# A change to a kernel

A Trainium2 kernel in Tile for eight cores. Each change is traced through the code before it is run; then its result is given, and at the end why.

## The inputs

From the reference program:

~~~python
D_MODEL = 1024
BATCH = 1
SEQ = 256
DEPTH = 2
CHUNK = 64
QBLK = 128
EPS = 1e-6
A_HEADS = 8
A_HEAD_DIM = 64
A_WIDTH = A_HEADS * A_HEAD_DIM
A_DECAY_LORA = 64
A_AAA_LORA = 64
A_GATE_LORA = 128
A_GN_EPS = 64e-5
A_DECAY_SCALE = 0.6065306597126334
A_SHIFT_COLS = 3 * A_WIDTH + A_DECAY_LORA + A_AAA_LORA + A_GATE_LORA
A_SPLIT_POINTS = (A_WIDTH, 2 * A_WIDTH, 3 * A_WIDTH, 3 * A_WIDTH + A_DECAY_LORA,
                  3 * A_WIDTH + A_DECAY_LORA + A_AAA_LORA)
B_HEADS = 8
B_HEAD_DIM = 64
B_WIDTH = B_HEADS * B_HEAD_DIM
C_HEADS = 4
C_QK_DIM = 64
C_V_DIM = 2 * C_QK_DIM
C_QK_COLS = C_HEADS * 2 * C_QK_DIM
C_WIDTH = C_HEADS * C_V_DIM
ROPE_THETA = 500000.0
C_ROT_DIMS = C_QK_DIM // 4
N_BRANCHES = 3
D_FF = 2816
CONV_WIDTH = 3
GROUP_POINTS = (A_SHIFT_COLS,
                A_SHIFT_COLS + 3 * B_WIDTH,
                A_SHIFT_COLS + 3 * B_WIDTH + 2 * C_QK_COLS + C_WIDTH)
IN_COLS = GROUP_POINTS[2] + N_BRANCHES * D_MODEL
def setup_float32(seed: int = 0) -> dict:
    key = jax.random.key(0)
    ks = iter(jax.random.split(key, 40))
    nrm = lambda shape, scale: scale * jax.random.normal(next(ks), shape, jnp.float32)
    L, D = DEPTH, D_MODEL
    return {
        'x': nrm((BATCH, SEQ, D), 1.0),
        'norm_mix_g': 1.0 + nrm((L, D), 0.02),
        'norm_ffn_g': 1.0 + nrm((L, D), 0.02),
        'w_in': nrm((L, D, IN_COLS), D ** -0.5),
        'rwkv_mu': jax.random.uniform(next(ks), (L, A_SHIFT_COLS), jnp.float32),
        'rwkv_w0': nrm((L, A_WIDTH), 0.5),
        'rwkv_w_up': nrm((L, A_DECAY_LORA, A_WIDTH), 0.5 * A_DECAY_LORA ** -0.5),
        'rwkv_a0': nrm((L, A_WIDTH), 0.5),
        'rwkv_a_up': nrm((L, A_AAA_LORA, A_WIDTH), 0.5 * A_AAA_LORA ** -0.5),
        'rwkv_g_up': nrm((L, A_GATE_LORA, A_WIDTH), A_GATE_LORA ** -0.5),
        'rwkv_k_k': 0.85 + nrm((L, A_WIDTH), 0.05),
        'rwkv_k_a': 1.0 + nrm((L, A_WIDTH), 0.05),
        'rwkv_r_k': nrm((L, A_HEADS, A_HEAD_DIM), 0.1),
        'rwkv_ln_w': 1.0 + nrm((L, A_WIDTH), 0.02),
        'rwkv_ln_b': nrm((L, A_WIDTH), 0.02),
        'diff_lambda': nrm((L, 4, C_QK_DIM), 0.1),
        'diff_subln_g': 1.0 + nrm((L, C_V_DIM), 0.02),
        'w_branch_a': nrm((L, A_WIDTH, D), A_WIDTH ** -0.5),
        'w_branch_b': nrm((L, B_WIDTH, D), B_WIDTH ** -0.5),
        'w_branch_c': nrm((L, C_WIDTH, D), C_WIDTH ** -0.5),
        'w_out': nrm((L, D, D), D ** -0.5),
        'ffn_w_up': nrm((L, D, 2 * D_FF), D ** -0.5),
        'ffn_conv_w': nrm((L, CONV_WIDTH, 2 * D_FF), CONV_WIDTH ** -0.5),
        'ffn_conv_b': nrm((L, 2 * D_FF), 0.02),
        'ffn_w_down': nrm((L, D_FF, D), D_FF ** -0.5),
        'norm_final_g': 1.0 + nrm((D,), 0.02),
    }
def setup_float32(seed=0):
    import zlib
    import numpy as np
    out = dict(_drawn_inputs(seed))
    spreads = {}
    factors = {'norm_ffn_g': 2.879,
     'rwkv_k_k': 8.0,
     'rwkv_ln_w': 7.148,
     'rwkv_ln_b': 6.401,
     'diff_lambda': 5.249,
     'diff_subln_g': 4.801,
     'ffn_conv_b': 2.954,
     'norm_final_g': 2.794}
    for name, (base, spread) in spreads.items():
        noise = np.random.default_rng([zlib.crc32(name.encode()), seed]).standard_normal(out[name].shape)
        drawn = base * np.exp(spread * noise) if base else spread * noise
        out[name] = __import__('jax').numpy.asarray(drawn.astype(out[name].dtype))
    for name, factor in factors.items():
        out[name] = (out[name] * factor).astype(out[name].dtype)
    return out
def setup_inputs():
    return {k: jnp.asarray(v).astype(jnp.bfloat16) for k, v in setup_float32(0).items()}
~~~

## The kernel

This version passes the check below. Parts that the changes do not touch are left out, as marked.

~~~python
import math
import numpy as np
import ml_dtypes
import concourse.bass as bass
from concourse import mybir
F32 = mybir.dt.float32
BF = mybir.dt.bfloat16
ACTF = mybir.ActivationFunctionType
ALU = mybir.AluOpType
AX = mybir.AxisListType
ALL = ("core_a", "core_b", "hbm")
L = 2
DBG = False
KAP = 0.6065306597126334 / 2.0
# ... lines 15 to 24 left out
def _consts():
    i = np.arange(128)
    eye = (i[:, None] == i[None, :]).astype(np.float32)
    ge = (i[:, None] >= i[None, :]).astype(np.float32)
# ... lines 29 to 31 left out
    mid = (i <= 63).astype(np.float32)[:, None]
    cum = np.concatenate([le - mid, lt - mid], axis=1)
    rope = np.zeros((128, 128), np.float32)
    for m in range(2):
        for d in range(8):
            rope[m * 64 + d + 8, m * 64 + d] = -1.0
            rope[m * 64 + d, m * 64 + d + 8] = 1.0
    inv = 500000.0 ** (-np.arange(0, 16, 2, dtype=np.float32) / 16.0)
    ang = np.arange(256, dtype=np.float32)[None, :] * inv[:, None].astype(np.float32)
    cs = np.ones((128, 256), np.float32)
    sn = np.zeros((128, 256), np.float32)
    for m in range(2):
# ... lines 44 to 50 stand in the diff
    c = 0
    for n, a in parts:
        off[n] = (c, a.shape[1])
        c += a.shape[1]
    tab = np.concatenate([a for _, a in parts], axis=1).astype(ml_dtypes.bfloat16)
    per = []
    for r in range(8):
        h = r % 2
        tq = h * 128 + i
        sk = np.arange(256)
        msk = np.where((sk[None, :] // 64) <= (tq[:, None] // 64), 0.0, NEG)
        per.append(np.concatenate([msk, cs[:, h * 128:h * 128 + 128], sn[:, h * 128:h * 128 + 128]], axis=1))
    per = np.stack(per).astype(ml_dtypes.bfloat16)
    return off, tab, per
def kernel(tc, ins, outs):
    nc = tc.nc
    from contextlib import ExitStack
    with ExitStack() as es:
        sb = es.enter_context(tc.sbuf_pool(name="sb", bufs=1))
        pp = es.enter_context(tc.psum_pool(name="pp", bufs=1))
        _body(tc, nc, ins, outs[0], sb, pp, es)
def _body(tc, nc, ins, out, sb, pp, es):
    V, S, G, T, SP = nc.vector, nc.scalar, nc.gpsimd, nc.tensor, nc.sync
    off, tab_np, per_np = _consts()
    tab_d = nc.inline_tensor(tab_np, name="ctab")
    per_d = nc.inline_tensor(per_np, name="cper")
# ... lines 77 to 83 stand in the diff
          "ra": 2, "rb": 2, "ro": 2}
    def sbt(shape, dt, name):
        cnt[0] += 1
        nb = int(np.prod(shape[1:])) * (4 if dt == F32 else 2)
        if name in ("xt", "xg0", "xsc", "of"):
            return sb.tile(shape, dt, name=f"{name}_{cnt[0]}", tag="big", bufs=3)
        if inlayer[0]:
            return sb.tile(shape, dt, name=f"{name}_{cnt[0]}", tag=name, bufs=NB.get(name, 1))
        return sb.tile(shape, dt, name=f"{name}_{cnt[0]}")
    BANKS = {"pj": 2, "pa": 2, "px": 2, "pb": 2}
    def ps(tag, shape=None, dt=F32):
        cnt[0] += 1
        shape = shape or [128, 256]
        full = [128, 512] if dt == F32 else [128, 1024]
        t = pp.tile(full, dt, name=f"{tag}_{cnt[0]}", tag=tag, bufs=BANKS[tag])
        n = int(np.prod(shape[1:]))
        v = t[0:shape[0], 0:n]
        if len(shape) == 3:
            v = v.rearrange("p (a b) -> p a b", a=shape[1])
        return v
    def mm(o, l, r, start, stop, **kw):
        T.matmul(o, lhsT=l, rhs=r, start=start, stop=stop, **kw)
    NT = tab_np.shape[1]
    eye = sbt([128, 128], BF, "eye")
# ... lines 108 to 110 left out
    per = sbt([128, 512], BF, "per")
    def C(n):
        o, w = off[n]
        return tab[:, o:o + w]
# ... lines 115 to 127 left out
        "gc": (1280, 128, 6912, 128),
    }
    class W:
        pass
    ws = []
# ... lines 133 to 139 stand in the diff
        w.up = sbt([128, 8, 704], BF, f"up{l}")
        w.dn = sbt([128, 3, 8, 128], BF, f"dn{l}")
        ws.append(w)
    FT = [(0, 128), (128, 128), (256, 96)]
    def load_win(l, names):
        src = ins["w_in"][l]
        for n in names:
            c, wd, base, mul = groups[n]
            if mul is None:
                sl = src[:, base:base + wd]
            elif mul == "c":
                sl = src[:, bass.ds(chead * 128 + base, wd)]
            else:
                sl = src[:, bass.ds(pid * mul + base, wd)]
            SP.dma_start(out=ws[l].win[:, :, c:c + wd], in_=sl.rearrange("(k p) c -> p k c", p=128))
# ... lines 155 to 163 stand in the diff
            SP.dma_start(out=ws[l].up[:, :, 352 * g:352 * g + 352],
                         in_=ins["ffn_w_up"][l][:, bass.ds(pid * 352 + 2816 * g, 352)].rearrange("(k p) c -> p k c", p=128))
    def load_dn(l):
        for t, (fo, fw) in enumerate(FT):
            SP.dma_start(out=ws[l].dn[0:fw, t, :, :],
                         in_=ins["ffn_w_down"][l].rearrange("(r q) c -> q r c", r=8)[fo:fo + fw])
# ... lines 170 to 179 stand in the diff
    SP.dma_start(out=eye[:], in_=tab_d[:, 0:128])
    for tb in range(2):
        SP.dma_start(out=xt[:, tb, :], in_=ins["x"][0, tb * 128:(tb + 1) * 128, :])
    Q = S
    Q.dma_start(out=prow[0:8, :], in_=ins["norm_mix_g"][0].rearrange("(k p) -> k p", p=128))
    for l in range(L):
        Q.dma_start(out=prow[14 + 2 * l:16 + 2 * l, :], in_=ins["rwkv_mu"][l, 1536:1792].rearrange("(w c) -> w c", w=2))
    G.dma_start(out=p64[:, 0:192].rearrange("l (g c) -> l g c", g=3),
                in_=ins["rwkv_mu"][:, 0:1536].rearrange("l (g c) -> l g c", g=3)[:, :, bass.ds(gpid * 64, 64)])
    G.dma_start(out=prow[8:9, :], in_=ins["norm_mix_g"][1:2, bass.ds(gpid * 128, 128)])
    for i, n in enumerate(("rwkv_a0", "rwkv_k_k", "rwkv_k_a")):
# ... lines 191 to 199 stand in the diff
    G.dma_start(out=gup[:], in_=ins["rwkv_g_up"][:, :, :].rearrange("l p c -> p l c"))
    G.dma_start(out=lnw[:].rearrange("p l c -> p (l c)"), in_=ins["rwkv_ln_w"][:, :].rearrange("l c -> (l c)").partition_broadcast(128))
    G.dma_start(out=lnb[:].rearrange("p l c -> p (l c)"), in_=ins["rwkv_ln_b"][:, :].rearrange("l c -> (l c)").partition_broadcast(128))
    G.dma_start(out=dlam[:].rearrange("p l a c -> p (l a c)"), in_=ins["diff_lambda"][:, :, :].rearrange("l a c -> (l a c)").partition_broadcast(128))
    G.dma_start(out=crow[0:6, :].rearrange("r (g c) -> r g c", g=2),
                in_=ins["ffn_conv_w"][:, :, :].rearrange("l j (g c) -> (l j) g c", g=2)[:, :, bass.ds(gpid * 352, 352)])
    G.dma_start(out=crow[6:8, :].rearrange("r (g c) -> r g c", g=2),
                in_=ins["ffn_conv_b"][:, :].rearrange("l (g c) -> l g c", g=2)[:, :, bass.ds(gpid * 352, 352)])
    SP.dma_start(out=tab[:], in_=tab_d[:, :])
    SP.dma_start(out=xsl[:], in_=ins["x"][0, :, bass.ds(pid * 128, 128)].rearrange("(b p) d -> p b d", p=128))
    load_win(0, ("qb", "kb", "vb", "cq", "ck", "cv"))
    SP.dma_start(out=per[:], in_=per_d[bass.ds(pid, 1), :, :].rearrange("o p c -> (o p) c"))
# ... lines 212 to 216 left out
    G.memset(mhalf[:], -0.5)
    onesf = sbt([128, 128], F32, "onesf")
    V.memset(onesf[:], 1.0)
    zb = sbt([128, 1], F32, "zb")
    mixbuf = [sbt([128, 257], BF, f"mixbuf{i}") for i in range(4)]
    for b in mixbuf:
        V.memset(b[:, 0:1], 0.0)
# ... lines 224 to 234 stand in the diff
        dests.append(exs[n][:])
    exs["F0"], exs["F1"] = exs["BC"], exs["M"]
    cc = es.enter_context(tc.collective(replica_groups=[list(range(8))], shared_outs=dests, sems=10 * L))
    semi = [0]
    def bcast(n, src, l):
# ... lines 240 to 242 left out
        inc = cc.remote_dma_broadcast_einops(dst, src, remote_sem=s, repeat="R p f -> S p R f")
        cc.wait_inc(s, inc, acquire=[dst])
        if DBG:
            d = nc.dram_tensor(f"dbg_ex{n}{l}", list(dst.shape), F32 if n[0] == "S" else BF)
# ... lines 247 to 251 left out
    ppr = ps("pa", [128, 8], BF)
# ... lines 253 to 258 left out
        S.activation(out=junk[:], in_=xt[:, tb, :], func=ACTF.Square, accum_out=ss0[:, tb:tb + 1])
    for k in range(8):
        p = ps(("px", "pb")[k % 2], [128, 256], BF)
# ... lines 262 to 269 left out
        V.tensor_scalar(out=ve[:], in0=ss, scalar1=1.0 / 1024.0, scalar2=1e-6, op0=ALU.mult, op1=ALU.add)
        vr = sbt([128, 2], F32, "vr0")
        G.tensor_tensor(out=vr[:], in0=ve[:], in1=mhalf[:], op=ALU.pow)
        return vr
    def bc_rs(vr, name):
# ... lines 275 to 277 left out
        p = ps("pb")
        mm(p, onesf[:], dgr[:].rearrange("p a b -> p (a b)"), True, True)
        rs = sbt([128, 256], F32, name)
# ... lines 281 to 284 left out
    rs = bc_rs(vr, "rs")
    inlayer[0] = False
    p64c = sbt([128, 12], F32, "p64c")
    pp2 = ps("pa", [128, 12], BF)
# ... lines 289 to 294 left out
    ppr2 = ps("pa", [128, 18], BF)
    tr_small(ppr2, prow[:, :], 18)
    V.tensor_copy(pcol[:, 8:18], ppr2[:, 8:18])
    vmu, a0, k_k, k_a, r_k = [(lambda i: (lambda l: p64c[0:64, i + l:i + l + 1]))(i) for i in (2, 4, 6, 8, 10)]
    der = sbt([64, 5, L], F32, "der")
    V.tensor_scalar(out=der[:, 0, :], in0=p64c[0:64, 6:8], scalar1=-1.0, scalar2=None, op0=ALU.mult)
    V.tensor_scalar(out=der[:, 1, :], in0=p64c[0:64, 6:8], scalar1=0.5, scalar2=None, op0=ALU.mult)
    V.tensor_scalar(out=der[:, 2, :], in0=p64c[0:64, 4:6], scalar1=0.5, scalar2=None, op0=ALU.mult)
    V.tensor_scalar(out=der[:, 3, :], in0=p64c[0:64, 8:10], scalar1=0.5, scalar2=None, op0=ALU.mult)
    V.tensor_scalar(out=der[:, 4, :], in0=p64c[0:64, 8:10], scalar1=-0.5, scalar2=1.0, op0=ALU.mult, op1=ALU.add)
    mus = sbt([128, L, 4, 2], F32, "mus")
    for l in range(L):
        V.tensor_copy(mus[:, l, 0, 0:1], pcol[:, 14 + 2 * l:15 + 2 * l])
        V.tensor_copy(mus[:, l, 3, 0:1], pcol[:, 15 + 2 * l:16 + 2 * l])
        V.tensor_copy(mus[:, l, 1, 0:1], p64c[:, l:l + 1])
        V.tensor_copy(mus[0:64, l, 2, 0:1], p64c[0:64, 2 + l:3 + l])
    for l in range(L):
        for i in (0, 1, 3):
# ... lines 313 to 326 stand in the diff
        xs = sbt([128, 256], F32, "xs")
        p = ps("pb", [128, 256], BF)
        for tb in range(2):
            T.transpose(p[:, tb * 128:(tb + 1) * 128], xsl[:, tb, :], eye[:])
        S.copy(xs[:], p)
        guh = sbt([128, L, 64], BF, "guh")
        G.tensor_scalar(out=guh[:], in0=gup[:], scalar1=0.5, scalar2=None, op0=ALU.mult)
        gfh = sbt([128, L], F32, "gfh")
        G.tensor_scalar(out=gfh[:], in0=pcol[:, 9:11], scalar1=0.5, scalar2=None, op0=ALU.mult)
        cw = sbt([128, 6, 8], F32, "cw")
        pc = ps("pb", [128, 6, 8], BF)
# ... lines 338 to 344 left out
        for l in range(L):
            linit = 0.8 - 0.6 * float(np.exp(-0.3 * l))
            pr = sbt([128, 2, 64], F32, "pr")
            G.tensor_tensor(out=pr[:], in0=dlam[:, l, 0:4:2, :], in1=dlam[:, l, 1:4:2, :], op=ALU.mult)
            sm = sbt([128, 2], F32, "sm")
            V.tensor_reduce(out=sm[:], in_=pr[:], axis=AX.X, op=ALU.add)
            ex = sbt([128, 2], F32, "ex")
            S.activation(out=ex[:], in_=sm[:], func=ACTF.Exp)
            lm = sbt([128, 1], F32, f"nlam{l}")
            V.tensor_tensor(out=lm[:], in0=ex[:, 1:2], in1=ex[:, 0:1], op=ALU.subtract)
            V.tensor_scalar(out=lm[:], in0=lm[:], scalar1=-linit, scalar2=None, op0=ALU.add)
            nlam.append(lm)
            sg = sbt([128, 1], F32, f"sg{l}")
# ... lines 358 to 363 stand in the diff
    for l in range(L):
        w = ws[l]
        def proj(c, wd, pt, rhs):
            for k in range(8):
                mm(pt, w.win[:, k, c:c + wd], rhs[:, k, :], k == 0, k == 7)
        if l > 0:
            pass
        def mixin(idx, c, n):
            pt = ps("pj", [n, 256])
# ... lines 373 to 410 stand in the diff
        fd0 = sbt([64, 1], F32, "fd0")
# ... lines 412 to 449 stand in the diff
            par = PAR[:, c, :, :].rearrange("p a t -> p (a t)")
            p1 = ps("pa")
# ... lines 452 to 514 stand in the diff
        V.tensor_copy(U1[:], X[1][:, 0:64])
        po = [ps("px", [128, 64]), ps("pa", [128, 64])]
        mm(po[0], LMK[0][:, 128:256], vt[:, 0, :], True, False)
        mm(po[0], LMB[0][:, 128:256], U0[:], False, True)
# ... lines 519 to 533 stand in the diff
        for c in range(2):
            mm(pg[:, c, 0:64], sgt[:, c * 128:(c + 1) * 128], guh[:, l, :], True, False)
            mm(pg[:, c, 0:64], C("ones"), guh[:, l, :], False, True)
            mm(pg[:, c, 64:65], rkk[:, c * 128:(c + 1) * 128], C("ones")[0:64, 0:1], True, True)
        gb_ = sbt([128, 2, 66], F32, "gb")
        S.copy(gb_[:, :, 0:65], pg[:, :, 0:65])
        w1 = sbt([128, 2, 64], F32, "w1")
        b1_ = sbt([128, 2, 64], F32, "b1")
        G.tensor_tensor(out=w1[:], in0=gb_[:, :, 0:64], in1=lnw[:, l, :].unsqueeze(1).to_broadcast([128, 2, 64]), op=ALU.mult)
        for c in range(2):
            V.scalar_tensor_tensor(out=b1_[:, c, :], in0=vt[:, c, :], scalar=gb_[:, c, 64:65], in1=lnb[:, l, :], op0=ALU.mult, op1=ALU.add)
        b2_ = sbt([128, 2, 64], F32, "b2")
        G.tensor_tensor(out=b2_[:], in0=b1_[:], in1=gb_[:, :, 0:64], op=ALU.mult)
# ... lines 547 to 552 left out
        V.tensor_scalar(out=ve[:], in0=mv[:, :, 1], scalar1=64e-5, scalar2=None, op0=ALU.add)
        vrg = sbt([128, 2], F32, "vr")
        G.tensor_tensor(out=vrg[:], in0=ve[:], in1=mhalf[:, 0:2], op=ALU.pow)
        y = sbt([128, 2, 64], BF, "y")
        t1 = sbt([128, 2, 64], F32, "t1")
        for c in range(2):
# ... lines 559 to 593 stand in the diff
            for k in range(8):
                mm(pvv, xsc[:, k, c * 128:(c + 1) * 128], w.win[:, k, 832:1024], k == 0, k == 7)
            S.copy(vbc[:, c, :], pvv)
        es_, sums = [], sbt([128, 2], F32, "sums")
        nm = sbt([128, 2], F32, "nm")
# ... lines 599 to 605 stand in the diff
            S.activation(out=e_[:], in_=pc_, func=ACTF.Exp, scale=0.125, bias=nm[:, m:m + 1], accum_out=sums[:, m:m + 1])
            es_.append(e_)
        rc = sbt([128, 1], F32, "rc")
# ... lines 609 to 614 stand in the diff
        for c in range(2):
            T.transpose(pat[:, c, :], At[:, c * 128:(c + 1) * 128], eye[:])
        ATs = sbt([128, 2, 128], BF, "ATs")
        S.copy(ATs[:], pat)
        poc = ps("pb", [128, 128])
# ... lines 620 to 623 left out
        S.activation(out=osq[:], in_=poc, func=ACTF.Square, scale=128.0 ** -0.5, accum_out=ms[:])
        s2 = sbt([128, 1], F32, "s2")
        V.scalar_tensor_tensor(out=s2[:], in0=sums[:, 0:1], scalar=1e-6, in1=sums[:, 0:1], op0=ALU.mult, op1=ALU.mult)
        V.tensor_tensor(out=s2[:], in0=s2[:], in1=ms[:], op=ALU.add)
        vsr = sbt([128, 1], F32, "vsr")
        G.tensor_tensor(out=vsr[:], in0=s2[:], in1=mhalf[:, 0:1], op=ALU.pow)
        oy = sbt([128, 128], BF, "oy")
        S.activation(out=oy[:], in_=poc, func=ACTF.Copy, scale=vsr[:])
        pyc = ps("pb", [128, 128], BF)
# ... lines 633 to 655 stand in the diff
        mm(pob[64:128, :], vbc[:, 1, 0:64], AB[:, 1, :], False, True)
        V.tensor_copy(payb[:, 128:256], pob)
        exBC = bcast("BC", payb[:], l)
        exA = bcast("A", payA[:], l)
        gts = []
        for gi in range(3):
            pgt = ps("pj")
            proj(1024 + gi * 128, 128, pgt, xsc)
            gt_ = sbt([128, 256], BF, "gt")
            S.activation(out=gt_[:], in_=pgt, func=ACTF.Tanh, scale=0.5)
            gts.append(gt_)
# ... lines 667 to 673 left out
        G.tensor_scalar(out=xsg[:], in0=xs[:], scalar1=pcol[:, 9 + l:10 + l], scalar2=None, op0=ALU.mult)
        pmC = ps("px")
        for h in range(4):
            mm(pmC.rearrange("p (a t) -> p a t", a=2), w.wc[:, h, :], exBC[:, 2 * h:2 * h + 2, 0:128], h == 0, h == 3)
        mC = sbt([128, 256], F32, "mC")
        V.scalar_tensor_tensor(out=mC[:], in0=gts[2][:], scalar=1.0, in1=pmC, op0=ALU.add, op1=ALU.mult)
        mB = sbt([128, 256], F32, "mB")
        for i in range(2):
            pmB = ps("pb", [128, 128])
            for h in range(8):
# ... lines 684 to 703 stand in the diff
            sqs = sbt([128, 256], BF, "sqs")
            S.activation(out=sqs[:], in_=xsv, func=ACTF.Square)
            pst = ps("pb", [128, 2])
            for tb in range(2):
                mm(pst[:, tb:tb + 1], sqs[:, tb * 128:(tb + 1) * 128], C("ones")[:, 0:1], True, True)
# ... lines 709 to 712 left out
            V.tensor_reduce(out=ss[:], in_=st_[:].rearrange("p r t -> p t r"), axis=AX.X, op=ALU.add)
            return make_rs(ss[:])
        vr1 = stats(xs1[:], "S1")
        rs1 = bc_rs(vr1, "rs")
        gn = pcol[:, 8:9] if l + 1 < L else pcol[:, 11:12]
# ... lines 718 to 737 stand in the diff
                V.tensor_tensor(out=ub[0:fw, 2:258], in0=pu[0:fw, :], in1=rs1[0:fw, :], op=ALU.mult)
            pcv = []
            for gi in range(2):
                ub = ubuf[gi * 3 + t]
                pc2 = ps("pa")
# ... lines 743 to 746 left out
            S.activation(out=sl_[0:fw, :], in_=pcv[0][0:fw, :], func=ACTF.Silu, bias=cw[0:fw, t, 6 + l:7 + l])
            act = sbt([128, 256], BF, f"act{t}")
            V.scalar_tensor_tensor(out=act[0:fw, :], in0=pcv[1][0:fw, :], scalar=cw[0:fw, 3 + t, 6 + l:7 + l], in1=sl_[0:fw, :],
                                   op0=ALU.add, op1=ALU.mult)
# ... lines 751 to 759 stand in the diff
        if l + 1 < L:
# ... lines 761 to 775 stand in the diff
            load_dn(l + 1)
    of = sbt([128, 2, 1024], BF, "of")
    for tb in range(2):
        p = ps("pa", [128, 8, 128], BF)
        for k in range(8):
            T.transpose(p[:, k, :], x2[:, k, tb * 128:(tb + 1) * 128], eye[:])
        V.tensor_scalar(out=of[:, tb, 0:512], in0=p.rearrange("p a b -> p (a b)")[:, 0:512], scalar1=vr[:, tb:tb + 1], scalar2=None, op0=ALU.mult)
        S.activation(out=of[:, tb, 512:1024], in_=p.rearrange("p a b -> p (a b)")[:, 512:1024], func=ACTF.Copy, scale=vr[:, tb:tb + 1])
        SP.dma_start(out=out[0, tb * 128:(tb + 1) * 128, :], in_=of[:, tb, :])
~~~

## The check

Each version is built for the chip and then run in the instruction-level simulator with its race detector on. The run must end, and the outputs must be finite and agree with the reference within bounds. A version can fail by a data race, a semaphore race, a deadlock, NaN or inf, wrong values, a read of memory that it has not written, or a refusal by the build. The simulator fills memory that was never written with NaN and refuses most reads of bytes that still belong to an earlier tile. Tile gives a tile its slot at its first write; tiles of one tag take their slots in the order in which the code first writes them, while other ready work may be reordered; a deadlock over slots is found when the kernel is built.

## Change 1, to the kernel above

~~~diff
--- before.py
+++ after.py
@@ -44,7 +44,7 @@
         for b in range(2):
             cs[m * 64 + b * 8:m * 64 + b * 8 + 8] = np.cos(ang)
             sn[m * 64 + b * 8:m * 64 + b * 8 + 8] = np.sin(ang)
-    parts = [("eye", eye), ("ones", np.ones((128, 128), np.float32)), ("ntri", -ge), ("nones", -np.ones((128, 128), np.float32)),
+    parts = [("eye", eye), ("ones", np.ones((128, 128), np.float32)), ("ntri", -8.0 * ge), ("nones", -8.0 * np.ones((128, 128), np.float32)),
              ("cum", cum), ("negb", np.concatenate([NEG * (1.0 - lt), NEG * (1.0 - lt), np.zeros((128, 128), np.float32)], axis=1)), ("rope", rope), ("cos", cs), ("sin", sn),
              ("mar", np.concatenate([lt, le], axis=1)), ("ml", gt)]
     off = {}
@@ -77,7 +77,7 @@
     pid = SP.partition_id()
     gpid = G.partition_id()
     chead = pid // 2
-    vhalf = V.partition_id() % 2
+    thalf = T.partition_id() % 2
     cnt = [0]
     inlayer = [False]
     NB = {"nq": 4, "xb": 4, "lc": 2, "LMB": 2, "LMK": 2, "gt": 3, "e": 2, "sl": 2, "xs": 2, "xsg": 2, "stp": 2, "dgr": 1,
@@ -133,7 +133,7 @@
     for l in range(L):
         w = W()
         w.win = sbt([128, 8, 1408], BF, f"win{l}")
-        w.wa = sbt([64, 8, 128], BF, f"wa{l}")
+        w.wa = sbt([128, 8, 128], BF, f"wa{l}")
         w.wb = sbt([128, 8, 128], BF, f"wb{l}")
         w.wc = sbt([128, 4, 128], BF, f"wc{l}")
         w.wo = sbt([128, 8, 128], BF, f"wo{l}")
@@ -155,9 +155,9 @@
     def load_br(l):
         w = ws[l]
         SP.dma_start(out=w.wc[:], in_=ins["w_branch_c"][l].rearrange("(h p) c -> p h c", p=128))
-        for i in range(2):
-            SP.dma_start(out=w.wb[64 * i:64 * i + 64, :, :], in_=ins["w_branch_b"][l].rearrange("(h p) c -> p h c", p=64))
-        SP.dma_start(out=w.wa[:], in_=ins["w_branch_a"][l].rearrange("(h p) c -> p h c", p=64))
+        for n, t in (("w_branch_b", w.wb), ("w_branch_a", w.wa)):
+            for i in range(2):
+                SP.dma_start(out=t[64 * i:64 * i + 64, :, :], in_=ins[n][l].rearrange("(h p) c -> p h c", p=64))
         SP.dma_start(out=w.wo[:], in_=ins["w_out"][l].rearrange("(h p) c -> p h c", p=128))
     def load_up(l):
         for g in range(2):
@@ -170,10 +170,10 @@
     prow = sbt([18, 128], BF, "prow")
     p64 = sbt([2, 448], BF, "p64")
     crow = sbt([8, 704], BF, "crow")
-    wup = sbt([64, L, 64], BF, "wup")
+    wup = sbt([128, L, 64], BF, "wup")
+    V.memset(wup[:], 0.0)
     aup = sbt([128, L, 64], BF, "aup")
     gup = sbt([128, L, 64], BF, "gup")
-    w0r = sbt([1, L, 64], BF, "w0r")
     lnw = sbt([128, L, 64], BF, "lnw")
     lnb = sbt([128, L, 64], BF, "lnb")
     dlam = sbt([128, L, 4, 64], BF, "dlam")
@@ -191,9 +191,9 @@
         Q.dma_start(out=p64[:, 192 + 64 * i:256 + 64 * i], in_=ins[n][:, :])
     Q.dma_start(out=p64[:, 384:448], in_=ins["rwkv_r_k"][:, 0, :])
     load_win(0, ("dd", "k", "r", "v"))
-    Q.dma_start(out=wup[:], in_=ins["rwkv_w_up"][:, :, :].rearrange("l p c -> p l c"))
+    Q.dma_start(out=wup[0:64, :, :], in_=ins["rwkv_w_up"][:, :, :].rearrange("l p c -> p l c"))
     Q.dma_start(out=aup[64:128, :, :], in_=ins["rwkv_a_up"][:, :, :].rearrange("l p c -> p l c"))
-    Q.dma_start(out=w0r[:], in_=ins["rwkv_w0"][:, :].rearrange("(o l) c -> o l c", o=1))
+    Q.dma_start(out=wup[64:65, :, :], in_=ins["rwkv_w0"][:, :].rearrange("(o l) c -> o l c", o=1))
     Q.dma_start(out=prow[9:11, :], in_=ins["norm_ffn_g"][:, :])
     Q.dma_start(out=prow[11:12, :], in_=ins["norm_final_g"][:].rearrange("(o c) -> o c", o=1))
     Q.dma_start(out=prow[12:14, :], in_=ins["diff_subln_g"][:, :])
@@ -224,11 +224,19 @@
     ubuf = [sbt([128, 258], BF, f"ubuf{i}") for i in range(6)]
     for b in ubuf:
         G.memset(b[:, 0:2], 0.0)
+    padded = {}
+    for n, shp in (("PAR", [128, 2, 2, 128]), ("PB", [128, 256]), ("PK", [128, 256]), ("kq", [128, 256]), ("tdw", [128, 256]),
+                   ("ZT", [128, 128]), ("kBp", [128, 256]), ("qr2", [128, 2, 128]), ("th", [128, 2, 128]), ("aum", [128, L, 2, 128])):
+        padded[n] = sbt(shp, BF, n)
+        (V if n in ("tdw", "th", "aum", "PB", "PAR") else G).memset(padded[n][:], 0.0)
+    V.memset(padded["tdw"][64:65, :], 1.0)
+    fst = sbt([128, 1], F32, "fst")
+    V.memset(fst[:], 0.0)
     vtz = sbt([128, 2, 128], BF, "vtz")
     V.memset(vtz[:], 0.0)
     exs = {}
     dests = []
-    for n, shp, dt in (("BC", [128, 8, 256], BF), ("A", [64, 8, 256], BF), ("M", [128, 8, 256], BF), ("X1", [128, 8, 256], BF),
+    for n, shp, dt in (("BC", [128, 8, 256], BF), ("A", [128, 8, 128], BF), ("M", [128, 8, 256], BF), ("X1", [128, 8, 256], BF),
                        ("S1", [128, 8, 2], F32), ("F2", [96, 8, 256], BF),
                        ("X2", [128, 8, 256], BF), ("S2", [128, 8, 2], F32)):
         exs[n] = sbt(shp, dt, f"ex{n}")
@@ -313,14 +321,16 @@
             V.tensor_scalar(out=mus[:, l, i, 1:2], in0=mus[:, l, i, 0:1], scalar1=-1.0, scalar2=1.0, op0=ALU.mult, op1=ALU.add)
         V.tensor_scalar(out=mus[0:64, l, 2, 1:2], in0=mus[0:64, l, 2, 0:1], scalar1=-1.0, scalar2=1.0, op0=ALU.mult, op1=ALU.add)
     md = [sbt([128, 4, 2, 128], BF, f"md{l}") for l in range(L)]
-    aum = sbt([128, L, 2, 64], BF, "aum")
+    aum = padded["aum"]
+    for l in range(L):
+        (V if l == 0 else G).memset(md[l][64:128, 2, :, :], 0.0)
     def build_md(l, E):
         for i in range(4):
-            n = 64 if i in (0, 2) else 128
+            n = 64 if i == 2 else 128
             for j in range(2):
                 E.tensor_scalar(out=md[l][0:n, i, j, 0:n], in0=eye[0:n, 0:n], scalar1=mus[0:n, l, i, j:j + 1], scalar2=None, op0=ALU.mult)
                 if i == 0:
-                    E.tensor_scalar(out=aum[64:128, l, j, :], in0=aup[64:128, l, :], scalar1=mus[64:128, l, 0, j:j + 1], scalar2=None,
+                    E.tensor_scalar(out=aum[64:128, l, j, 0:64], in0=aup[64:128, l, :], scalar1=mus[64:128, l, 0, j:j + 1], scalar2=None,
                                     op0=ALU.mult)
     build_md(0, V)
     def late_setup():
@@ -358,6 +368,13 @@
             V.tensor_scalar(out=sg[:], in0=pcol[:, 12 + l:13 + l], scalar1=1.0 - linit, scalar2=None, op0=ALU.mult)
             subgs.append(sg)
         return xs, guh, gfh, cw, nlam, subgs
+    def warm(n, src):
+        p = ps("pj")
+        for _ in range(n):
+            mm(p, eye[:], src, True, True)
+    dact = sbt([128, 2], F32, "dact")
+    def preload(func, src):
+        S.activation(out=dact[:, 0:1], in_=src, func=func)
     inlayer[0] = True
     xall = xg0
     late = None
@@ -373,38 +390,36 @@
             proj(c, n, pt, xall)
             V.tensor_tensor(out=mixbuf[idx][0:n, 1:257], in0=pt, in1=rs[0:n, :], op=ALU.mult)
             return mixbuf[idx]
-        def mixmm(o, idx, n, b):
-            mm(o, md[l][0:n, idx, 0, 0:n], b[0:n, 0:256], True, False)
-            mm(o, md[l][0:n, idx, 1, 0:n], b[0:n, 1:257], False, True)
+        def mixmm(o, idx, b):
+            mm(o, md[l][:, idx, 0, :], b[:, 0:256], True, False)
+            mm(o, md[l][:, idx, 1, :], b[:, 1:257], False, True)
+        PAR, PB, PK, kq, tdw, ZT, th = [padded[n] for n in ("PAR", "PB", "PK", "kq", "tdw", "ZT", "th")]
         b0 = mixin(0, 128, 128)
-        pdw = ps("pa", [64, 256])
-        mixmm(pdw, 0, 64, b0)
-        paa = ps("pa", [64, 256])
+        pdw = ps("pa")
+        mixmm(pdw, 0, b0)
+        paa = ps("pa")
         for j in range(2):
-            mm(paa, aum[64:128, l, j, :], b0[64:128, j:j + 256], j == 0, j == 1)
-        tdw = sbt([64, 256], BF, "tdw")
-        S.activation(out=tdw[:], in_=pdw, func=ACTF.Tanh)
+            mm(paa, aum[:, l, j, :], b0[:, j:j + 256], j == 0, j == 1)
+        S.activation(out=tdw[0:64, :], in_=pdw[0:64, :], func=ACTF.Tanh)
         pz = ps("pa", [128, 2, 64])
-        mm(pz, C("ones")[0:1, :], w0r[0:1, l, :].unsqueeze(1).to_broadcast([1, 2, 64]), True, True)
-        for c in range(2):
-            mm(pz[:, c, :], tdw[:, c * 128:(c + 1) * 128], wup[:, l, :], False, True, skip_group_check=True)
-        th = sbt([128, 2, 64], BF, "th")
-        S.activation(out=th[:], in_=pz, func=ACTF.Tanh, scale=0.5)
-        pcum = ps("px", [64, 2, 256])
-        mm(pcum, C("ones")[:, 0:64], C("cum").unsqueeze(1).to_broadcast([128, 2, 256]), True, True)
-        for c in range(2):
-            mm(pcum[:, c, :], th[:, c, :], C("cum"), False, True, skip_group_check=True)
+        for c in range(2):
+            mm(pz[:, c, :], tdw[:, c * 128:(c + 1) * 128], wup[:, l, :], True, True)
+        S.activation(out=th[:, :, 0:64], in_=pz, func=ACTF.Tanh, scale=0.5)
+        pcum_ = ps("px", [128, 2, 256])
+        mm(pcum_, C("ones"), C("cum").unsqueeze(1).to_broadcast([128, 2, 256]), True, True)
+        for c in range(2):
+            mm(pcum_[:, c, :], th[:, c, :], C("cum"), False, True, skip_group_check=True)
+        pcum = pcum_[0:64]
         b1 = mixin(1, 0, 128)
-        pk = ps("px", [128, 256])
-        mixmm(pk, 1, 128, b1)
+        pk = ps("px")
+        mixmm(pk, 1, b1)
         tha = sbt([64, 256], BF, "tha")
-        S.activation(out=tha[:], in_=paa, func=ACTF.Tanh, scale=0.5, bias=der[:, 2, l:l + 1])
+        S.activation(out=tha[:], in_=paa[0:64, :], func=ACTF.Tanh, scale=0.5, bias=der[:, 2, l:l + 1])
         E1 = sbt([64, 256], BF, "E1")
         E1i = sbt([64, 256], BF, "E1i")
         E2 = sbt([64, 256], BF, "E2")
         v2 = lambda t: t.rearrange("p (c t) -> p c t", c=2)
-        kq = sbt([64, 256], BF, "kq")
-        S.activation(out=kq[:], in_=pk[0:64, :], func=ACTF.Square, scale=k_k(l))
+        S.activation(out=kq[0:64, :], in_=pk[0:64, :], func=ACTF.Square, scale=k_k(l))
         S.activation(out=v2(E1i[:]), in_=pcum[:, :, 0:128], func=ACTF.Exp, scale=KAP)
         S.activation(out=v2(E2[:]), in_=pcum[:, :, 128:256], func=ACTF.Exp, scale=-KAP)
         S.activation(out=v2(E1[:]), in_=pcum[:, :, 0:128], func=ACTF.Exp, scale=-KAP)
@@ -412,38 +427,22 @@
         S.copy(fd0[:], pcum[:, 0, 127:128])
         pn = ps("pa", [128, 2])
         for c in range(2):
-            mm(pn[:, c:c + 1], kq[:, c * 128:(c + 1) * 128], C("ones")[0:64, 0:1], True, True)
+            mm(pn[:, c:c + 1], kq[:, c * 128:(c + 1) * 128], C("ones")[:, 0:1], True, True)
         n2r = sbt([128, 2], F32, "n2r")
         V.tensor_scalar(out=n2r[:], in0=pn, scalar1=1e-24, scalar2=None, op0=ALU.max)
         V.reciprocal(n2r[:], n2r[:])
-        PAR = sbt([64, 2, 2, 128], BF, "PAR")
-        PB = sbt([64, 256], BF, "PB")
-        PK = sbt([64, 256], BF, "PK")
         a1 = sbt([64, 256], BF, "a1")
         V.tensor_scalar(out=a1[:], in0=tha[:], scalar1=der[:, 1, l:l + 1], scalar2=der[:, 1, l:l + 1], op0=ALU.mult, op1=ALU.add)
         ab = sbt([64, 256], BF, "ab")
         V.tensor_tensor(out=ab[:], in0=pk[0:64, :], in1=a1[:], op=ALU.mult)
-        V.tensor_tensor(out=PB[:], in0=ab[:], in1=E1i[:], op=ALU.mult)
-        V.scalar_tensor_tensor(out=PAR[:, :, 0, :], in0=v2(pk[0:64, :]), scalar=der[:, 0, l:l + 1], in1=v2(E2[:]), op0=ALU.mult, op1=ALU.mult)
-        V.tensor_tensor(out=PAR[:, :, 1, :], in0=v2(pk[64:128, :]), in1=v2(E1[:]), op=ALU.mult)
         km = sbt([64, 256], BF, "km")
         V.tensor_scalar(out=km[:], in0=tha[:], scalar1=der[:, 3, l:l + 1], scalar2=der[:, 4, l:l + 1], op0=ALU.mult, op1=ALU.add)
         kp = sbt([64, 256], BF, "kp")
         V.tensor_tensor(out=kp[:], in0=pk[0:64, :], in1=km[:], op=ALU.mult)
-        V.tensor_tensor(out=PK[:], in0=kp[:], in1=E1i[:], op=ALU.mult)
-        b2 = mixin(2, 384, 64)
-        pv = ps("pb", [128, 2, 64])
-        for c in range(2):
-            for j in range(2):
-                mm(pv[:, c, :], b2[0:64, c * 128 + j:c * 128 + j + 128], md[l][0:64, 2, j, 0:64], j == 0, j == 1)
-        vt = vtz[:, :, 0:64]
-        S.copy(vt, pv)
-        fd = sbt([64, 1], F32, "fd")
-        V.tensor_tensor(out=fd[:], in0=pcum[:, 1, 128:129], in1=fd0[:], op=ALU.subtract)
-        fst = sbt([64, 1], F32, "fst")
-        S.activation(out=fst[:], in_=fd[:], func=ACTF.Exp, scale=KAP)
-        rkk = sbt([64, 256], BF, "rkk")
-        V.scalar_tensor_tensor(out=rkk[:], in0=pk[64:128, :], scalar=r_k(l), in1=kp[:], op0=ALU.mult, op1=ALU.mult)
+        V.tensor_tensor(out=PB[0:64, :], in0=ab[:], in1=E1i[:], op=ALU.mult)
+        V.scalar_tensor_tensor(out=PAR[0:64, :, 0, :], in0=v2(pk[0:64, :]), scalar=der[:, 0, l:l + 1], in1=v2(E2[:]), op0=ALU.mult, op1=ALU.mult)
+        V.tensor_tensor(out=PAR[0:64, :, 1, :], in0=v2(pk[64:128, :]), in1=v2(E1[:]), op=ALU.mult)
+        V.tensor_tensor(out=PK[0:64, :], in0=kp[:], in1=E1i[:], op=ALU.mult)
         P, Pt, LMK, LMB, X = [None] * 2, [None] * 2, [None] * 2, [None] * 2, [None] * 2
         for c in range(2):
             cs = slice(c * 128, (c + 1) * 128)
@@ -452,63 +451,83 @@
             mm(p1, PB[:, cs], par, True, True)
             LMB[c] = sbt([128, 256], BF, "LMB")
             V.scalar_tensor_tensor(out=LMB[c][:], in0=p1, scalar=n2r[:, c:c + 1], in1=C("mar"), op0=ALU.mult, op1=ALU.mult)
-        for c in range(2):
-            plc = ps("pa", [128, 128], BF)
-            T.transpose(plc, LMB[c][:, 0:128], eye[:])
+        plc = ps("pb", [128, 2, 128], BF)
+        for c in range(2):
+            T.transpose(plc[:, c, :], LMB[c][:, 0:128], eye[:])
             lc = sbt([128, 128], BF, "lc")
-            (V.tensor_copy if c == 0 else S.copy)(lc[:], plc)
+            (V.tensor_copy if c == 0 else S.copy)(lc[:], plc[:, c, :])
             P[c] = lc[:]
             Pt[c] = LMB[c][:, 0:128]
+        def square(i, c):
+            pq = ps("pa", [128, 2, 128])
+            mm(pq[:, 1, :], P[c], Pt[c], True, True)
+            if i < 5:
+                mm(pq[:, 0, :], Pt[c], P[c], True, True)
+            return pq
+        pqs = [square(0, c) for c in range(2)]
+        b2 = mixin(2, 384, 128)
+        pv = ps("pb", [128, 2, 64])
+        for c in range(2):
+            for j in range(2):
+                mm(pv[:, c, :], b2[:, c * 128 + j:c * 128 + j + 128], md[l][:, 2, j, 0:64], j == 0, j == 1)
+        vt = vtz[:, :, 0:64]
+        S.copy(vt, pv)
+        p2 = ps("pb", [128, 2, 256])
         for c in range(2):
             cs = slice(c * 128, (c + 1) * 128)
             par = PAR[:, c, :, :].rearrange("p a t -> p (a t)")
-            p2 = ps("pa")
-            mm(p2, PK[:, cs], par, True, True)
+            mm(p2[:, c, :], PK[:, cs], par, True, True)
             LMK[c] = sbt([128, 256], BF, "LMK")
-            V.tensor_tensor(out=LMK[c][:], in0=p2, in1=C("mar"), op=ALU.mult)
+            V.tensor_tensor(out=LMK[c][:], in0=p2[:, c, :], in1=C("mar"), op=ALU.mult)
+        rkk = sbt([64, 256], BF, "rkk")
+        V.scalar_tensor_tensor(out=rkk[:], in0=pk[64:128, :], scalar=r_k(l), in1=kp[:], op0=ALU.mult, op1=ALU.mult)
+        fd = sbt([64, 1], F32, "fd")
+        V.tensor_tensor(out=fd[:], in0=pcum[:, 1, 128:129], in1=fd0[:], op=ALU.subtract)
+        S.activation(out=fst[0:64, :], in_=fd[:], func=ACTF.Exp, scale=KAP)
         n_ = [64, 128]
         for c in range(2):
             X[c] = ps("px", [128, n_[c]])
             mm(X[c], LMK[c][:, 0:128], vtz[:, c, 0:n_[c]], True, True)
             if c == 1:
-                mm(X[c][:, 64:128], PAR[:, 1, 0, :], eye[0:64, 0:64], False, True, skip_group_check=True)
-        pbt = ps("pb", [128, 2, 64], BF)
-        T.transpose(pbt[:, 0, :], PB[:, 0:128], eye[0:64, 0:64])
-        T.transpose(pbt[:, 1, :], PK[:, 0:128], eye[0:64, 0:64])
-        bt = sbt([128, 2, 64], BF, "bt")
+                mm(X[c][:, 64:128], PAR[:, 1, 0, :], eye[:, 0:64], False, True, skip_group_check=True)
+        pbt = ps("pb", [128, 2, 128], BF)
+        T.transpose(pbt[:, 0, :], PB[:, 0:128], eye[:])
+        T.transpose(pbt[:, 1, :], PK[:, 0:128], eye[:])
+        bt = sbt([128, 2, 128], BF, "bt")
         S.activation(out=bt[:, 0, :], in_=pbt[:, 0, :], func=ACTF.Copy, scale=n2r[:, 0:1])
         S.copy(bt[:, 1, :], pbt[:, 1, :])
-        ZT = None
         for i in range(7):
+            nP, nPt = [None] * 2, [None] * 2
             for c in range(2):
                 if i < 6:
-                    pq = ps("pa", [128, 2, 128])
-                    mm(pq[:, 1, :], P[c], Pt[c], True, True)
-                    if i < 5:
-                        mm(pq[:, 0, :], Pt[c], P[c], True, True)
-                xb = sbt([128, n_[c]], BF, "xb")
-                (V.tensor_copy if c == 0 else S.copy)(xb[:], X[c])
-                mm(X[c], Pt[c], xb[:], False, True, skip_group_check=True)
-                if i == 6 and c == 1:
-                    pzt = ps("pa", [64, 128])
-                    mm(pzt, xb[:, 64:128], eye[:], True, False)
-                    mm(pzt, xb[:, 64:128], Pt[c], False, True)
-                    ZT = sbt([64, 128], BF, "ZT")
-                    S.copy(ZT[:], pzt)
-                if i < 6:
+                    pq = pqs[c]
                     nq = sbt([128, 2, 128], BF, "nq")
                     ev = V.tensor_copy if c == 0 else S.copy
                     if i < 5:
                         ev(nq[:], pq)
                     else:
                         ev(nq[:, 1, :], pq[:, 1, :])
-                    P[c], Pt[c] = nq[:, 0, :], nq[:, 1, :]
+                    nP[c], nPt[c] = nq[:, 0, :], nq[:, 1, :]
+            oP, oPt = P, Pt
+            if i < 6:
+                P, Pt = nP, nPt
+                if i < 5:
+                    pqs = [square(i + 1, c) for c in range(2)]
+            for c in range(2):
+                xb = sbt([128, n_[c]], BF, "xb")
+                (V.tensor_copy if c == 0 else S.copy)(xb[:], X[c])
+                mm(X[c], oPt[c], xb[:], False, True, skip_group_check=True)
+                if i == 6 and c == 1:
+                    pzt = ps("pa", [128, 128])
+                    mm(pzt, xb[:], eye[:], True, False)
+                    mm(pzt, xb[:], oPt[c], False, True)
+                    S.copy(ZT[0:64, :], pzt[64:128, :])
         U0 = sbt([128, 64], BF, "U0")
         V.tensor_copy(U0[:], X[0])
-        pS = ps("pa", [64, 64])
+        pS = ps("pa", [128, 64])
         mm(pS, bt[:, 1, :], vt[:, 0, :], True, False)
         mm(pS, bt[:, 0, :], U0[:], False, True)
-        S0 = sbt([64, 64], BF, "S0")
+        S0 = sbt([128, 64], BF, "S0")
         V.tensor_scalar(out=S0[:], in0=pS, scalar1=fst[:], scalar2=None, op0=ALU.mult)
         mm(X[1][:, 0:64], ZT[:], S0[:], False, True, skip_group_check=True)
         U1 = sbt([128, 64], BF, "U1")
@@ -519,15 +538,21 @@
         mm(po[1], LMK[1][:, 128:256], vt[:, 1, :], True, False)
         mm(po[1], PAR[:, 1, 1, :], S0[:], False, False)
         mm(po[1], LMB[1][:, 128:256], U1[:], False, True)
-        V.tensor_scalar(out=zb[:], in0=U1[:, 0:1], scalar1=0.0, scalar2=None, op0=ALU.mult)
         if late is None:
             inlayer[0] = False
             late = late_setup()
             xs, guh, gfh, cw, nlam, subgs = late
             inlayer[0] = True
-        b3 = mixin(3, 256, 128)
+        xsc = sbt([128, 8, 256], BF, "xsc")
+        for k in range(8):
+            E = V if k in (1, 3, 5) else G
+            E.tensor_tensor(out=xsc[:, k, :], in0=xall[:, k, :], in1=rs[:], op=ALU.mult)
+        b3 = mixbuf[3]
+        pt3 = ps("pj")
+        proj(256, 128, pt3, xsc)
+        S.copy(b3[:, 1:257], pt3)
         pdg = ps("pb")
-        mixmm(pdg, 3, 128, b3)
+        mixmm(pdg, 3, b3)
         sgt = sbt([128, 256], BF, "sgt")
         S.activation(out=sgt[:], in_=pdg, func=ACTF.Tanh, scale=0.5)
         pg = ps("pb", [128, 2, 66])
@@ -559,35 +584,35 @@
             V.scalar_tensor_tensor(out=t1[:, c, :], in0=po[c], scalar=mv[:, c, 0:1], in1=w1[:, c, :], op0=ALU.subtract, op1=ALU.mult)
         for c in range(2):
             V.scalar_tensor_tensor(out=y[:, c, :], in0=t1[:, c, :], scalar=vrg[:, c:c + 1], in1=b2_[:, c, :], op0=ALU.mult, op1=ALU.add)
-        py = ps("pa", [64, 256], BF)
-        for c in range(2):
-            T.transpose(py[:, c * 128:(c + 1) * 128], y[:, c, :], eye[:])
-        payA = sbt([64, 256], BF, "payA")
+        py = ps("pa", [128, 128], BF)
+        T.transpose(py, y[:].rearrange("p c v -> p (c v)"), eye[:])
+        payA = sbt([128, 128], BF, "payA")
         V.tensor_copy(payA[:], py)
-        xsc = sbt([128, 8, 256], BF, "xsc")
-        for k in range(8):
-            E = V if k in (1, 3, 5) else G
-            E.tensor_tensor(out=xsc[:, k, :], in0=xall[:, k, :], in1=rs[:], op=ALU.mult)
         pck = ps("pj")
         proj(704, 128, pck, xsc)
         ck = sbt([128, 256], BF, "ck")
         S.copy(ck[:], pck)
-        pcq = ps("pj")
-        proj(576, 128, pcq, xsc)
+        pcq = ps("pj", [128, 128])
+        for k in range(8):
+            mm(pcq, w.win[:, k, 576:704], xsc[:, k, bass.ds(thalf * 128, 128)], k == 0, k == 7)
         cqs = sbt([128, 128], BF, "cqs")
-        V.tensor_copy(cqs[:], pcq[:, bass.ds(vhalf * 128, 128)])
-        def rope(src, cosap, sinap, n):
+        S.copy(cqs[:], pcq)
+        def rope(src, cosap, sinap, n, split=None):
             pr_ = ps("pb", [128, n])
             mm(pr_, C("rope"), src, True, True)
             a_ = sbt([128, n], BF, "ra")
             G.tensor_tensor(out=a_[:], in0=src, in1=cosap, op=ALU.mult)
             b_ = sbt([128, n], BF, "rb")
             V.tensor_tensor(out=b_[:], in0=pr_, in1=sinap, op=ALU.mult)
+            if split is not None:
+                for m in range(2):
+                    V.tensor_tensor(out=split[m * 64:(m + 1) * 64, m, :], in0=a_[m * 64:(m + 1) * 64, :], in1=b_[m * 64:(m + 1) * 64, :], op=ALU.add)
+                return split
             o_ = sbt([128, n], BF, "ro")
             V.tensor_tensor(out=o_[:], in0=a_[:], in1=b_[:], op=ALU.add)
             return o_
         kr_ = rope(ck[:], C("cos"), C("sin"), 256)
-        qr_ = rope(cqs[:], per[:, 256:384], per[:, 384:512], 128)
+        qr_ = rope(cqs[:], per[:, 256:384], per[:, 384:512], 128, padded["qr2"])
         vbc = sbt([128, 2, 192], BF, "vbc")
         for c in range(2):
             pvv = ps("pj", [128, 192])
@@ -599,7 +624,7 @@
         for m in range(2):
             pc_ = ps("pb")
             mm(pc_, eye[:], per[:, 0:256], True, False)
-            mm(pc_, qr_[m * 64:(m + 1) * 64, :], kr_[m * 64:(m + 1) * 64, :], False, True)
+            mm(pc_, qr_[:, m, :], kr_[:], False, True)
             V.tensor_reduce(out=nm[:, m:m + 1], in_=pc_, axis=AX.X, op=ALU.max)
             V.tensor_scalar(out=nm[:, m:m + 1], in0=nm[:, m:m + 1], scalar1=-0.125, scalar2=None, op0=ALU.mult)
             e_ = sbt([128, 256], BF, "e")
@@ -609,6 +634,7 @@
         V.reciprocal(rc[:], sums[:, 1:2])
         qn = sbt([128, 1], F32, "qn")
         V.scalar_tensor_tensor(out=qn[:], in0=sums[:, 0:1], scalar=nlam[l][:], in1=rc[:], op0=ALU.mult, op1=ALU.mult)
+        V.tensor_scalar(out=zb[:], in0=sums[:, 1:2], scalar1=0.0, scalar2=None, op0=ALU.mult)
         At = sbt([128, 256], BF, "At")
         V.scalar_tensor_tensor(out=At[:], in0=es_[1][:], scalar=qn[:], in1=es_[0][:], op0=ALU.mult, op1=ALU.add)
         pat = ps("pb", [128, 2, 128], BF)
@@ -633,23 +659,22 @@
         T.transpose(pyc, oy[:], eye[:])
         payb = sbt([128, 256], BF, "payb")
         V.tensor_scalar(out=payb[:, 0:128], in0=pyc, scalar1=subgs[l][:], scalar2=None, op0=ALU.mult)
+        qB = mixbuf[2]
+        kBp = padded["kBp"]
         pqk = ps("pj")
         proj(448, 128, pqk, xsc)
-        qB = sbt([64, 256], BF, "qB")
-        kB = sbt([64, 256], BF, "kB")
-        S.activation(out=qB[:], in_=pqk[0:64, :], func=ACTF.Copy, scale=0.125)
-        S.copy(kB[:], pqk[64:128, :])
-        pz_ = ps("pb", [128, 3, 128])
+        S.copy(kBp[64:128, :], pqk[64:128, :])
+        pz_ = ps("pj", [128, 3, 128])
         mm(pz_, eye[:], C("negb"), True, True)
         for c in range(2):
-            mm(pz_[:, c, :], kB[:, c * 128:(c + 1) * 128], qB[:, c * 128:(c + 1) * 128], False, True, skip_group_check=True)
-        mm(pz_[:, 2, :], kB[:, 0:128], qB[:, 128:256], False, True, skip_group_check=True)
+            mm(pz_[:, c, :], kBp[:, c * 128:(c + 1) * 128], qB[:, 1 + c * 128:1 + (c + 1) * 128], False, True, skip_group_check=True)
+        mm(pz_[:, 2, :], kBp[:, 0:128], qB[:, 129:257], False, True, skip_group_check=True)
         spb = sbt([128, 3, 128], BF, "spb")
-        S.activation(out=spb[:], in_=pz_, func=ACTF.Softplus, bias=zb[:])
+        S.activation(out=spb[:], in_=pz_, func=ACTF.Softplus, scale=0.125, bias=zb[:])
         mm(pz_[:, 2, :], C("nones"), spb[:, 1, :], False, False, skip_group_check=True)
         mm(pz_, C("ntri"), spb[:].rearrange("p a b -> p (a b)"), False, True, skip_group_check=True)
         AB = sbt([128, 3, 128], BF, "ABt")
-        S.activation(out=AB[:], in_=pz_, func=ACTF.Exp)
+        S.activation(out=AB[:], in_=pz_, func=ACTF.Exp, scale=0.125)
         pob = ps("pb", [128, 128])
         mm(pob[0:64, :], vbc[:, 0, 0:64], AB[:, 0, :], True, True)
         mm(pob[64:128, :], vbc[:, 0, 0:64], AB[:, 2, :], True, False)
@@ -684,20 +709,24 @@
                 mm(pmB, w.wb[64 * i:64 * i + 64, h, :], exBC[64 * i:64 * i + 64, h, 128:256], h == 0, h == 7)
             V.scalar_tensor_tensor(out=mB[:, i * 128:i * 128 + 128], in0=gts[1][:, i * 128:i * 128 + 128], scalar=1.0, in1=pmB, op0=ALU.add, op1=ALU.mult)
         V.tensor_tensor(out=mB[:], in0=mB[:], in1=mC[:], op=ALU.add)
-        pmA = ps("pa")
-        for h in range(8):
-            mm(pmA, w.wa[:, h, :], exA[:, h, :], h == 0, h == 7)
         mA = sbt([128, 256], F32, "mA")
-        V.scalar_tensor_tensor(out=mA[:], in0=gts[0][:], scalar=1.0, in1=pmA, op0=ALU.add, op1=ALU.mult)
+        for i in range(2):
+            pmA = ps("pa", [128, 128])
+            for h in range(8):
+                mm(pmA, w.wa[64 * i:64 * i + 64, h, :], exA[64 * i:64 * i + 64, h, :], h == 0, h == 7)
+            V.scalar_tensor_tensor(out=mA[:, i * 128:i * 128 + 128], in0=gts[0][:, i * 128:i * 128 + 128], scalar=1.0, in1=pmA, op0=ALU.add, op1=ALU.mult)
         paym = sbt([128, 256], BF, "paym")
         V.tensor_tensor(out=paym[:], in0=mA[:], in1=mB[:], op=ALU.add)
         exM = bcast("M", paym[:], l)
+        warm(13, paym[:])
+        preload(ACTF.Silu, paym[:, 0:1])
         pw = ps("pa")
         for k in range(8):
             mm(pw, w.wo[:, k, :], exM[:, k, :], k == 0, k == 7)
         payx = sbt([128, 256], BF, "payx")
         V.scalar_tensor_tensor(out=payx[:], in0=pw, scalar=gfh[:, l:l + 1], in1=xsg[:], op0=ALU.mult, op1=ALU.add)
         x1 = bcast("X1", payx[:], l)
+        warm(13, payx[:])
         xs1 = sbt([128, 256], F32, "xs1")
         V.scalar_tensor_tensor(out=xs1[:], in0=pw, scalar=0.5, in1=xs[:], op0=ALU.mult, op1=ALU.add)
         def stats(xsv, n):
@@ -718,20 +747,14 @@
         xs1g = sbt([128, 256], F32, "xsg")
         G.tensor_scalar(out=xs1g[:], in0=xs1[:], scalar1=gn, scalar2=None, op0=ALU.mult)
         if l + 1 < L:
-            w1l = ws[l + 1].win
-            V.tensor_copy(w1l[0:1, 0, 0:1], x1[0:1, 0, 0:1])
-            V.tensor_copy(w1l[0:1, 0, 64:65], x1[0:1, 0, 0:1])
-            V.tensor_copy(w1l[0:1, 0, 128:129], x1[0:1, 0, 0:1])
-            V.tensor_copy(w1l[0:1, 0, 384:385], x1[0:1, 0, 0:1])
-            V.tensor_copy(w1l[0:1, 0, 448:449], x1[0:1, 0, 0:1])
-            V.tensor_copy(w1l[0:1, 0, 512:513], x1[0:1, 0, 0:1])
+            S.copy(ws[l + 1].win[0:1, 0, 0:576:64], x1[0:1, 0, 0:9])
             load_win(l + 1, ("dd", "k", "r", "v", "qb", "kb"))
             build_md(l + 1, G)
         pd = ps("px")
         for t in range(3):
             fo, fw = FT[t]
             for gi in range(2):
-                pu = ps("pj")
+                pu = ps("pb" if t == 1 else "pj")
                 for k in range(8):
                     mm(pu[0:fw, :], w.up[:, k, gi * 352 + fo:gi * 352 + fo + fw], x1[:, k, :], k == 0, k == 7)
                 ub = ubuf[gi * 3 + t]
@@ -751,9 +774,12 @@
             exF = bcast(f"F{t}", act[0:fw, :], l)
             for r in range(8):
                 mm(pd, w.dn[0:fw, t, r, :], exF[:, r, :], t == 0 and r == 0, t == 2 and r == 7)
+        if l + 1 < L:
+            preload(ACTF.Exp, act[:, 0:1])
         payx2 = sbt([128, 256], BF, "payx")
         V.scalar_tensor_tensor(out=payx2[:], in0=pd, scalar=gn, in1=xs1g[:], op0=ALU.mult, op1=ALU.add)
         x2 = bcast("X2", payx2[:], l)
+        warm(13, payx2[:])
         xs = sbt([128, 256], F32, "xs")
         V.tensor_tensor(out=xs[:], in0=pd, in1=xs1[:], op=ALU.add)
         vr = stats(xs[:], "S2")
@@ -761,15 +787,11 @@
             rs = bc_rs(vr, "rs")
             xall = x2
             wn = ws[l + 1]
-            for c in (576, 704, 832, 896, 1024, 1152, 1280):
-                V.tensor_copy(wn.win[0:1, 0, c:c + 1], x2[0:1, 0, 0:1])
-            for tt in (wn.wc, wn.wa, wn.wo, wn.up):
-                V.tensor_copy(tt[0:1, 0, 0:1], x2[0:1, 0, 0:1])
-            V.tensor_copy(wn.up[0:1, 0, 352:353], x2[0:1, 0, 0:1])
-            for i in range(2):
-                V.tensor_copy(wn.wb[64 * i:64 * i + 1, 0, 0:1], x2[64 * i:64 * i + 1, 0, 0:1])
-            for t in range(3):
-                V.tensor_copy(wn.dn[0:1, t, 0, 0:1], x2[0:1, 0, 0:1])
+            S.copy(wn.win[0:1, 0, 576:1408:64], x2[0:1, 0, 0:13])
+            for tt in (wn.wc, wn.wa, wn.wb, wn.wo):
+                S.copy(tt[:, 0, 0:1], x2[:, 0, 0:1])
+            S.copy(wn.up[0:1, 0, 0:704:352], x2[0:1, 0, 0:2])
+            S.copy(wn.dn[0:1, 0:3, 0, 0], x2[0:1, 0, 0:3])
             load_win(l + 1, ("vb", "cq", "ck", "cv", "ga", "gb", "gc"))
             load_br(l + 1)
             load_up(l + 1)
~~~

### Trace

1. The diff in order.
- `ntri`/`nones` scaled by 8; `vhalf` becomes `thalf` on the tensor engine.
- `wa` becomes [128,8,128] and is loaded twice; `wup` becomes 128 rows, zeroed, with w0 in row 64; `w0r` goes.
- New `padded` tiles, `fst` [128,1], exchange "A" [128,8,128].
- `md`/`aum` widened; rows 64:128 of `md[l]` index 2 zeroed.
- New `warm` (tag pj), `dact`, `preload`.
- Decay path, PAR/PB/PK, transposes and the solve loop use 128 rows; `plc` and `p2` move to pb.
- `xsc` and `b3` reordered; `payA` [128,128]; `cqs` through a dynamic rhs; `rope` gains `split`.
- `qB = mixbuf[2]`, `kBp`, `pz_` moves to pj, scale 0.125; `pmA` in two halves.
- Warm and preload calls; `pu` on pb for t=1; marker copies before the layer-1 loads merged.

2. Decay path. Does row 64 of `tdw` supply w0? It is memset to 1.0, `wup[64:65]` receives w0, and the activation writes only `tdw[0:64]`. Rows 65:128 are zero on both sides. Thus `pz` equals the old sum. The two `pz` halves each start their own group in one bank; the second start clears bits, not data (PSUM page of the Trainium skill), and neither half accumulates later. Sound.

3. `md`, `aum`. For i=0, n is now 128, so `md[l][:,0,j,:]` is written in full. For i=2, rows 0:64 columns 0:64 come from `build_md`, rows 64:128 from the memset, and the reader takes only columns 0:64. `aum` rows 0:64 and columns 64:128 stay zero. Nothing unwritten is read.

4. `mixin(2, 384, 128)` projects v and, at 448, q. `mixbuf[2]` rows 64:128 hold q times `rs`; column 0 is zeroed for all rows. `kBp` rows 64:128 get k, and rows 0:64 are zero, so v drops out of the product. The columns `1 + c*128` skip the shift column. Scale: q is unscaled, the -8 tables match `scale=0.125` in the Softplus and the Exp. The value of NEG is left out, so the eighth of it cannot be evaluated here.

5. Solve loop. Initially pq c0, c1 fill the two pa slots. i=0: both are evacuated to nq, `square(1)` is issued, and X uses `oPt`, the original. i=4 issues `square(5)`, which writes only `[:,1,:]`. i=5 copies only that half, and no square follows. i=6 uses the Pt after six squarings, as before. nq has four slots; the pair of i+2 reuses the pair of i, whose last reader is the X update in i+1, earlier in the code. P at i=5 is an unwritten half with no reader. `pzt` takes pa after the squares are evacuated; `ZT[0:64]` reads rows 64:128 of it, which come from the right half of xb. Rows 64:128 of S0 are zero times zero. This closes.

6. PSUM slots. px: `pcum_`, `pk`, X0, X1, `po[0]`. Reads of `pcum` (`fd`) and `pk` (`rkk`) precede X in the code. pb: plc, pv, p2, pbt, each evacuated before the slot returns. pj: pqk is read into `kBp`; `pz_` is finished at `AB`, before the second `pgt` needs its slot. Warm tiles have no reader and free after the last matmul. No cycle is visible.

7. Branch A and rope. `py` puts chunk 0 on rows 0:64 and chunk 1 on rows 64:128; both halves of `wa` are loaded. The two `pmA` tiles occupy different banks, so row tiles 0 and 64 do not meet in one bank. `qr2` receives diagonal blocks, with both inputs at the same start partition; its other blocks are zero.

8. Marker copies. `0:576:64` is nine elements and covers 0, 64, 128, 384, 448, 512; `576:1408:64` is thirteen. `wb` and `wa` are marked on all 128 rows, so each half load meets its marker; `up` gets 0 and 352, `dn` three tiles. Each later load still follows the exchange read.

9. `zb` moves to `sums[:, 1:2]` times 0. `accum_out` with m=1 writes that column before. Finite.

10. Preloads. `preload(ACTF.Silu, paym[:, 0:1])`: `paym` is written on 128 rows. Then `preload(ACTF.Exp, act[:, 0:1])` stands after the t loop, guarded by `l + 1 < L`, so it runs in layer 0. Which `act` is it? The last trip, t=2, with `FT[2] = (256, 96)`: `act = sbt([128, 256], BF, "act2")`, followed by `V.scalar_tensor_tensor(out=act[0:fw, :], ...)` with fw=96. Do rows 96:128 have a writer? The next statement is the broadcast of `act[0:fw, :]`, a read; no line stands between, and no printed line fills "act2" elsewhere. The tag includes t, so act0 and act1, whose fw is 128, have other slots. Layer 0 is the slot's first use. `preload` reads `src` across 128 partitions into `dact[:, 0:1]`. Thus 32 partitions of one column are read without having been written.

11. Does something hide it? `dact` has no printed consumer, so the outputs would remain finite; but the check counts the read itself, and those bytes hold NaN in the simulator. The dependency order covers rows 0:96 only and cannot supply the rest.

12. Weighing: the act2 read is certain on every schedule, in layer 0, and comes before any doubtful place such as the unseen NEG value. The other moved accesses close. The forecast is a read of never-written memory at the Exp preload.

Verdict before the run: it reads memory that it has not written, or goes out of bounds (chance of passing: 6 in 100).

### Result

The version read memory that it had not written, or went out of bounds.

~~~text
concourse.bass_interp.WorkerFailure: Worker process crashed during simulation: 2 (exit code 1), 3 (exit code 1), 5 (exit code 1), 7 (exit code 1), 8 (exit code 1)
Worker 2 raised RuntimeError: Attempt to read data for sbuf tensor act2_290_1138 (id: 204) accessed memory that's partially uninitialized
(The other workers' errors are in this exception's `raised`, and on stderr.)
~~~

## Trying a fix

Step 10 found it. The `act2_290_1138` of the message is the tile of `t = 2`; `fw` is 96, and `preload(ACTF.Exp, act[:, 0:1])` also reads rows 96 to 127. The repair must bound both operands by `fw`; `paym` for Silu is written in full.

~~~diff
--- before.py
+++ after.py
@@ -776,5 +776,5 @@
                 mm(pd, w.dn[0:fw, t, r, :], exF[:, r, :], t == 0 and r == 0, t == 2 and r == 7)
         if l + 1 < L:
-            preload(ACTF.Exp, act[:, 0:1])
+            S.activation(out=dact[0:fw, 0:1], in_=act[0:fw, 0:1], func=ACTF.Exp)
         payx2 = sbt([128, 256], BF, "payx")
         V.scalar_tensor_tensor(out=payx2[:], in0=pd, scalar=gn, in1=xs1g[:], op0=ALU.mult, op1=ALU.add)
~~~

After the loop `fw` is still 96, so the Exp reads exactly the rows that `scalar_tensor_tensor` wrote, and its output has the same 96 partitions. It still waits for the last `act`, and no slot or tile is added. The remaining risk is what the stop hid: the marker copies after `x2`, layer 1 with its reused padded tiles, and the final values under the left-out `NEG`. Those were traced without a fault, so a pass is likely. Chance of passing: 85 in 100.

The patched version passed the check.

The run confirms that the read past the written rows was the only stop on the checked path; the patched version was not run on a chip. The patch cures the fault and gives up only the helper at this call. "must bound both operands by `fw`" is too strong: reading fewer of the written rows, or a fully written source, would also do. "Those were traced without a fault" fails for `NEG`, which step 4 left open, and for layer 1's reuse of the padded tiles, which no step took up.

## Why change 1 failed

The deciding rule comes from the check's statement: a version can fail by a read of memory that it has not written, here even though no printed line uses the value. Before the change no printed line read the last trip's tile beyond `0:fw`.

On a chip the extra rows would hold whatever was left there, and the result goes to `dact`, which no printed line reads. By the code, only the checker objects; not run on a chip.

The trace in hindsight. Step 10 decided it by taking the shape of the last trip. Step 11 rightly found no reader of `dact` among the printed lines.

Step 8's counts hold: `0:576:64` gives 9 columns and `576:1408:64` gives 13. Step 4 left the value of `NEG` open because its line is left out; the patched version has the same scaled tables, which settles that doubt for the check. Steps 5, 6 and 7 concern lines that the patched version also has.

One clause is false. Step 12 says that the `act2` read comes before any doubtful place such as the unseen `NEG` value, but `mm(pz_, eye[:], C("negb"), True, True)` stands earlier in layer 0 than the Exp preload. The forecast does not rest on that order: the read of unwritten rows is there whatever `NEG` is.

To carry over. When an added instruction reads a loop's tile after the loop, take the last trip's shape and compare the rows written with the rows read, even if the result is thrown away.
